# Two-layer transformer encoder with gated feed-forward, two-group attention and per-layer embeddings

A Trainium2 kernel in Tile, and a series of changes to it. Each change is traced through the code, then its result is given.

The kernel runs `DEPTH` layers; the printed stages are feed-forward blocks, a mixer with two groups of eight heads, and a gated per-layer embedding. The operands of `mm3` are cut into a high F32R part on the scalar engine and a low part on the vector engine, and `mm3` adds three of the four part products in PSUM. `Weights` streams 1024-column chunks through `wraw`, `whi` and `wlo` slots, and the residual stays in `x_sb`. `Pace` is a host-side clock that decides in which order the code issues instructions, while `can`, `take` and `give` keep count of the banks and scratch slots. On the chip, semaphores derived from the program order of tile accesses order the engines and DMAs.

## The inputs

The reference program's inputs, by name, type and shape:

~~~text
x: float32 [1, 256, 1024]
p: float32 [2, 1, 256, 256]
rel_bias: float32 [32, 16]
norm_ffn1: float32 [2, 1024]
ffn1_w_in: float32 [2, 1024, 5632]
ffn1_w_out: float32 [2, 2816, 1024]
norm_mix: float32 [2, 1024]
w_qkv: float32 [2, 1024, 2304]
q_norm_a: float32 [2, 64]
k_norm_a: float32 [2, 64]
q_norm_b: float32 [2, 64]
k_norm_b: float32 [2, 64]
sink_b: float32 [2, 8]
w_o: float32 [2, 1024, 1024]
norm_ffn2: float32 [2, 1024]
ffn2_w_in: float32 [2, 1024, 5632]
ffn2_w_out: float32 [2, 2816, 1024]
norm_ple: float32 [2, 1024]
w_ple_gate: float32 [2, 1024, 1024]
w_ple_proj: float32 [2, 256, 1024]
~~~

## The kernel

This version passes the check below. Parts that the changes do not touch are left out, as marked.

~~~python
import heapq
import math
from contextlib import ExitStack
import numpy as np
import concourse.bass as bass
import concourse.tile as tile
from concourse import mybir
from concourse._compat import with_exitstack
from concourse.masks import make_identity
F32 = mybir.dt.float32
F32R = mybir.dt.float32r
AF = mybir.ActivationFunctionType
ALU = mybir.AluOpType
AX = mybir.AxisListType
PSUM = bass.MemoryType.PSUM
DM, S, DEPTH, HD = 1024, 256, 2, 64
NHA, NHB, NKV = 8, 8, 2
NB, MAXD = 32, 1024
DFF = 2816
PLE = 256
EPS = 1e-6
NEG = -1e30
KD = DM // 128
FB = 256
NFB = DFF // FB
SCALE = HD ** -0.5
# ... lines 27 to 45 left out
QKV_BLOCKS = (("ka", 512, 512), ("qa", 0, 512), ("va", 1024, 512), ("kvb", 2048, 256), ("qb", 1536, 512))
def column_chunks(w, starts, width):
    blocks = [np.concatenate([w[:, :, c:c + width] for c in cols], axis=2) for cols in starts]
    v = np.stack(blocks, axis=1)
    cw = v.shape[-1]
    v = v.reshape(DEPTH, len(starts), KD * cw // 1024, 1024 // cw, 128, cw)
    return np.ascontiguousarray(v.transpose(0, 1, 2, 4, 3, 5)).reshape(DEPTH, len(starts), -1, 128, 1024)
def lay_out(inputs):
# ... lines 54 to 56 left out
    for name in ("ffn1", "ffn2"):
        starts = [(j * FB, DFF + j * FB) for j in range(NFB)]
        d[name + "_in"] = column_chunks(a[name + "_w_in"], starts, FB)
        d[name + "_out"] = a[name + "_w_out"].reshape(DEPTH, -1, 128, DM)
    d["qkv"] = np.concatenate([column_chunks(a["w_qkv"], [(c0,)], cw)[:, 0] for _, c0, cw in QKV_BLOCKS], axis=1)
    for name, w in (("wo", "w_o"), ("gate", "w_ple_gate"), ("ple", "w_ple_proj")):
        d[name] = a[w].reshape(DEPTH, -1, 128, DM)
    x = a["x"][0].reshape(2, 128, DM)
    d["x"] = x
    d["xT"] = a["x"][0].T.reshape(4, 2, 128, S).transpose(0, 2, 1, 3)
    d["pT"] = a["p"][:, 0].reshape(DEPTH, S, 2, 128).transpose(0, 3, 2, 1)
    g = [a[n].reshape(DEPTH * KD, 128) for n in ("norm_ffn1", "norm_mix", "norm_ffn2", "norm_ple")]
    g += [np.concatenate([a[n], a[n]], axis=1) for n in ("q_norm_a", "k_norm_a", "q_norm_b", "k_norm_b")]
    d["gains"] = np.concatenate(g).T
    d["sink"] = a["sink_b"].reshape(1, -1)
    d["bias"] = np.concatenate([a["rel_bias"], sel])
    d["distance"] = np.concatenate([onehot, masks])
    return {name: np.ascontiguousarray(v) for name, v in d.items()}
WARM = 20
XT_LOADED = (3.8, 6.0, 8.2, 10.3)
W_LOADED = ((4.5, 5.2), (6.7, 7.4), (8.9, 9.6), (11.0, 11.8))
X_LOADED = (14.4, 17.3)
ALIGN_CONST, ALIGN_SM = 8, 208
OUT_UNITS = [(j, kc, t) for j in range(NFB - 2) for kc in range(2) for t in range(2)]
OUT_BEHIND = {j: OUT_UNITS[-(-len(OUT_UNITS) * (j - 1) // (NFB - 1)):-(-len(OUT_UNITS) * j // (NFB - 1))] for j in range(1, NFB)}
OUT_LEFT = [(j, kc) for j in range(NFB - 2, NFB) for kc in range(2)]
COLUMN_GROUP = 8
class Pace:
    LAG, TO_PE, FROM_PE = 0.16, 0.1, 0.19
    def __init__(self):
        self.now = self.act_t = self.dve_t = self.pool_t = 0.0
        self.events, self.seq = [], 0
        self.due = {"act": [], "dve": []}
        self.fill = None
    def pe(self, cost, ready=0.0):
        self.now = max(self.now, ready + self.TO_PE) + cost
    def done(self):
        return self.now + self.FROM_PE
    def act(self, n, ready=0.0, sbuf=False, scale=False, total=False):
        self.act_t = max(self.act_t, ready) + 0.051 + n / 1200 + 0.042 * sbuf + 0.093 * (scale + total)
        return self.act_t + self.LAG
    def dve(self, n, ready=0.0, scale=False):
        self.dve_t = max(self.dve_t, ready) + (0.13 if scale else 0.069) + n / 960
        return self.dve_t + self.LAG
    def pool(self, n, ready=0.0):
        self.pool_t = max(self.pool_t, ready) + 0.3 + 0.165 * n
        return self.pool_t + self.LAG
    def at(self, t, fn, engine=None, prio=0):
        heapq.heappush(self.events, (t, self.seq, fn, engine, prio))
        self.seq += 1
    def check(self):
        busy = True
        while busy:
            busy = False
            while self.events and self.events[0][0] <= self.now:
                t, n, fn, engine, prio = heapq.heappop(self.events)
                if engine is None:
                    fn()
                else:
                    heapq.heappush(self.due[engine], (prio, t, n, fn))
            for engine, queue in self.due.items():
                if queue and (self.act_t if engine == "act" else self.dve_t) <= self.now + 0.5:
                    heapq.heappop(queue)[3]()
                    busy = True
        if self.fill:
            self.fill()
    def until(self, cond):
        self.check()
        while not cond():
            self.now += 0.05
            self.check()
class Weights:
    RAW, SPLIT = 4, 8
    def __init__(self, nc, pace, raw_pool, hi_pool, lo_pool):
        self.nc, self.pace = nc, pace
        self.raw_pool, self.hi_pool, self.lo_pool = raw_pool, hi_pool, lo_pool
        self.q, self.raw, self.parts, self.uses = [], {}, {}, []
        self.loaded = self.cut = self.at = self.free = 0
        self.load_t, self.arrived, self.after = 0.0, {}, {}
        self.issued = self.lowered = 0
        self.lo_due, self.when, self.freed = [], {}, {}
    def add(self, src, pieces, uses=2):
        self.q.append((src, pieces))
        self.uses.append(uses)
        return len(self.q) - 1
    def load(self, halves=False):
        raw = self.raw_pool.tile([128, 1024], F32, tag="wraw", name="wraw")
        self.raw[self.loaded] = raw
        for s in ((slice(0, 512), slice(512, 1024)) if halves else (slice(0, 1024),)):
            self.nc.sync.dma_start(out=raw[:, s], in_=self.q[self.loaded][0][:, s])
        self.load_t = max(self.load_t, self.pace.dve_t) + 1.5
        self.arrived[self.loaded] = self.load_t + 2.0
        for dst, src in self.after.pop(self.loaded, []):
            self.nc.sync.dma_start(out=dst, in_=src)
            self.load_t += 1.5 if self.loaded < 8 else 0.0
        self.loaded += 1
    def ready(self):
        return max(self.arrived.get((self.cut, self.at), self.arrived[self.cut]), self.freed.get(self.cut - self.SPLIT, 0.0))
    def piece(self):
        nc, pace = self.nc, self.pace
        if self.loaded <= self.cut:
            self.lows(self.issued - 1)
        raw, pieces = self.raw[self.cut], self.q[self.cut][1]
        if self.at == 0:
            hi = self.hi_pool.tile([128, 1024], F32R, tag="whi", name="whi")
            lo = self.lo_pool.tile([128, 1024], F32R, tag="wlo", name="wlo")
            self.parts[self.cut] = (hi, lo)
        hi, lo = self.parts[self.cut]
        n = 0
        while n < 512 and self.at < len(pieces):
            a, b, g = pieces[self.at]
            if g is None:
                nc.scalar.copy(hi[:, a:b], raw[:, a:b])
            else:
                nc.scalar.activation(hi[:, a:b], raw[:, a:b], AF.Copy, scale=g)
            done = pace.act(b - a, self.ready(), sbuf=True, scale=g is not None)
            def low(a=a, b=b, g=g, done=done, c=self.cut):
                if g is None:
                    nc.vector.tensor_tensor(out=lo[:, a:b], in0=raw[:, a:b], in1=hi[:, a:b].bitcast(F32), op=ALU.subtract)
                else:
                    nc.vector.scalar_tensor_tensor(
                        out=lo[:, a:b], in0=raw[:, a:b], scalar=g, in1=hi[:, a:b].bitcast(F32),
                        op0=ALU.mult, op1=ALU.subtract)
                self.when[c] = pace.dve(b - a, done, scale=g is not None)
            self.lo_due.append((self.cut, low))
            pace.at(done, lambda n=self.issued: self.lows(n), "dve", 5)
            self.issued += 1
            n += b - a
            self.at += 1
        if self.at == len(pieces):
            self.at = 0
            self.cut += 1
    def lows(self, n):
        while self.lowered <= n:
            c, low = self.lo_due.pop(0)
            low()
            self.lowered += 1
            if c < self.cut and not (self.lo_due and self.lo_due[0][0] == c):
                del self.raw[c]
                while self.loaded < min(len(self.q), c + 1 + self.RAW):
                    self.load()
    def pump(self):
        p = self.pace
        while self.cut < min(len(self.q), self.free + self.SPLIT):
# ... lines 201 to 206 left out
            self.piece()
    def get(self, c):
        while self.cut <= c:
            self.piece()
        n = sum(1 for d in self.lo_due if d[0] <= c)
        if n:
            self.lows(self.lowered + n - 1)
        return self.parts[c]
    def used(self, c):
        self.uses[c] -= 1
        self.freed[c] = self.pace.done()
        while self.free < len(self.q) and self.uses[self.free] == 0:
            self.parts.pop(self.free, None)
            self.free += 1
@with_exitstack
def encoder(ctx: ExitStack, tc, ins, out):
    nc = tc.nc
    P = 128
    const = ctx.enter_context(tc.tile_pool(name="const", bufs=1))
    wraw_p = ctx.enter_context(tc.tile_pool(name="wraw", bufs=Weights.RAW))
    whi_p = ctx.enter_context(tc.tile_pool(name="whi", bufs=Weights.SPLIT))
    wlo_p = ctx.enter_context(tc.tile_pool(name="wlo", bufs=Weights.SPLIT))
    act_p = ctx.enter_context(tc.tile_pool(name="actp", bufs=1))
    sm = ctx.enter_context(tc.tile_pool(name="sm", bufs=4))
    att = ctx.enter_context(tc.tile_pool(name="att", bufs=1))
    dram = ctx.enter_context(tc.tile_pool(name="dram", bufs=1, space=bass.MemoryType.DRAM))
    ps_acc = ctx.enter_context(tc.tile_pool(name="ps_acc", bufs=4, space=PSUM))
    ps_mm = ctx.enter_context(tc.tile_pool(name="ps_mm", bufs=2, space=PSUM))
    ps_tp = ctx.enter_context(tc.tile_pool(name="ps_tp", bufs=1, space=PSUM))
# ... lines 236 to 240 left out
    def can(kind):
        return slots[kind][turn[kind]] <= pace.now
    def take(kind, *tiles):
# ... lines 244 to 249 left out
        return tiles[0] if len(tiles) == 1 else tiles
    def give(tile, t=0.0):
        kind, k, _ = owner.pop(id(tile))
        slots[kind][k] = t
    def bank(kind):
        pool = {"acc": ps_acc, "mm": ps_mm}.get(kind, ps_tp)
        return take(kind, pool.tile([P, 512], F32, tag=kind, name=kind))
    def scratch(kind):
        return take(kind, sm.tile([P, 512], F32, tag=kind, name=kind, bufs=2))
    def when(fn, *kinds):
        def go():
            if all(can(kind) for kind in kinds):
                fn()
            else:
                pace.at(pace.now + 0.2, go)
        go()
    def new_acc():
        return [[bank("acc") for _ in range(2)] for _ in range(2)]
    W = Weights(nc, pace, wraw_p, whi_p, wlo_p)
    pace.fill = W.pump
    gains = const.tile([P, 72], F32, name="gains")
    const.tile([P, ALIGN_CONST], F32, name="align_const")
    def gain(n, i, k):
        c = 16 * n + 8 * i + k
        return gains[:, c:c + 1]
    def add_cols(src, cw, n, i, uses=2):
        nk = 1024 // cw
        return [W.add(src[c], [(k * cw, (k + 1) * cw, gain(n, i, nk * c + k)) for k in range(nk)], uses)
                for c in range(KD // nk)]
    def add_rows(src, g=None, uses=2):
        return W.add(src, [(0, 512, g), (512, 1024, g)], uses)
    def add_ffn(i, n, name):
# ... lines 282 to 292 left out
    for i in range(DEPTH):
# ... lines 294 to 302 left out
        plan.append(d)
    def mm(ps, lhsT, rhs, start, stop, ready=0.0):
        nc.tensor.matmul(ps, lhsT=lhsT, rhs=rhs, start=start, stop=stop)
        pace.pe(0.0125 + rhs.shape[-1] / 2400, ready)
    def mm3(ps, ah, al, wh, wl, first, last, ready=0.0):
        mm(ps, ah, wh, first, False, ready)
        mm(ps, ah, wl, False, False)
        mm(ps, al, wh, False, last)
    def unit_cols(ps, a, t, ids, c, cw, kks=None):
        nk = 1024 // cw
        pace.until(lambda: all(a.cell[t][k].get("lo") for k in range(c * nk, c * nk + nk)))
        kks = kks or range(nk)
        wh, wl = W.get(ids[c])
        for kk in kks:
            k = c * nk + kk
            s = slice(kk * cw, (kk + 1) * cw)
            mm3(ps[:, :cw], a.hi[t][:, k, :], a.lo[t][:, k, :], wh[:, s], wl[:, s], k == 0, k == KD - 1,
                max(W.when[ids[c]], a.cell[t][k]["lo"]))
            if kk == nk - 1:
                W.used(ids[c])
            pace.check()
    def unit_rows(acc, ah, al, c, first, last, ready):
        wh, wl = W.get(c)
        for n in range(2):
            s = slice(n * 512, (n + 1) * 512)
            mm3(acc[n], ah, al, wh[:, s], wl[:, s], first, last, max(W.when[c], ready))
            if n == 1:
                W.used(c)
            pace.check()
    def transposes(kind, blocks, ready=0.0):
        tp = bank(kind)
        for n, src in blocks:
            nc.tensor.transpose(tp[:, n * P:(n + 1) * P], src, ident)
            pace.pe(0.11, ready)
        return tp
    def with_bank(kind, t, fn):
        def go():
            if not can(kind):
                pace.at(pace.now + 0.1, go)
            else:
                fn()
        pace.at(t, go)
    def parts(hi, lo, src, n, scale=None, bank=None, then=None, ready=None, prio=1):
        cell = {}
        def high():
            if scale is None:
                nc.scalar.copy(hi, src)
            else:
                nc.scalar.activation(hi, src, AF.Copy, scale=scale)
            cell["hi"] = pace.act(n, ready, scale=scale is not None)
            pace.at(cell["hi"], low, "dve", prio)
        def low():
            if scale is None:
                nc.vector.tensor_tensor(out=lo, in0=src, in1=hi.bitcast(F32), op=ALU.subtract)
            else:
                nc.vector.scalar_tensor_tensor(out=lo, in0=src, scalar=scale, in1=hi.bitcast(F32), op0=ALU.mult, op1=ALU.subtract)
            cell["lo"] = pace.dve(n, cell["hi"], scale=scale is not None)
            if bank is not None:
                give(bank, cell["lo"])
            if then:
                then(cell["lo"])
        ready = pace.done() if ready is None else ready
        pace.at(ready, high, "act", prio)
        return cell
    def tile_L():
        return take("L", att.tile([P, 2, S], F32, tag="L", name="L", bufs=4))
    x_sb = const.tile([P, 2, DM], F32, name="x_sb")
    sm.tile([P, ALIGN_SM], F32, tag="align", name="align", bufs=1)
    xT_in = [tile_L() for _ in range(4)]
    nc.sync.dma_start(out=gains, in_=ins["gains"])
    for n in range(4):
        nc.sync.dma_start(out=xT_in[n], in_=ins["xT"][n])
        W.load(halves=True)
        W.arrived.update({(n, 0): W_LOADED[n][0], (n, 1): W_LOADED[n][1]})
    W.load_t = 11.0
    sink = const.tile([P, DEPTH, NHB], F32, name="sink")
    sk_in = ins["sink"]
    W.after = {4: [(x_sb[:, 0, :], ins["x"][0])], 5: [(x_sb[:, 1, :], ins["x"][1])]}
    W.after[8] = [(sink, bass.AP(sk_in.tensor, sk_in.offset, [[0, P], [NHB, DEPTH], [1, NHB]]))]
    minus_sink = const.tile([P, DEPTH, NHB], F32, name="minus_sink")
    rb = const.tile([NB + 2, NHA + NHB], F32, name="rb")
    oh_t = scratch("qn")
    oh = oh_t[:NB + 2, :]
    W.after[8] += [(rb, ins["bias"]), (oh, ins["distance"])]
    ident = const.tile([P, P], F32, name="ident")
    make_identity(nc, ident)
    half_t = const.tile([P, 16], F32, name="half_t")
    nc.vector.memset(half_t, -0.5)
    zero_t = const.tile([P, 64], F32, name="zero_t")
    nc.vector.memset(zero_t, 0.0)
    junk_t = const.tile([P, 1], F32, name="junk_t")
    gqk = const.tile([P, 2, DEPTH], F32, name="gqk")
    bias_d = dram.tile([16, 512], F32, name="bias_d")
# ... lines 396 to 413 left out
    xhl = const.tile([P, KD, 4, P], F32R, name="xhl")
    rms_b = const.tile([P, S], F32, name="rms_b")
    vah = const.tile([P, 2, 4, 3 * HD], F32R, name="vah")
    val = const.tile([P, 2, 4, 3 * HD], F32R, name="val")
    vbh = const.tile([P, 2, NKV, 3 * HD], F32R, name="vbh")
    vbl = const.tile([P, 2, NKV, 3 * HD], F32R, name="vbl")
    kah, kal = (const.tile([P, NHA // 2, 2, S], F32R, name=n) for n in ("kah", "kal"))
    kbh, kbl = (const.tile([P, 1, NKV, S], F32R, name=n) for n in ("kbh", "kbl"))
    def zero_pads():
        def zero(dst, dst_rows=slice(0, P)):
            shape = list(dst.shape)
            zeros = zero_t[dst_rows, 0:1] if len(shape) == 3 else zero_t
            nc.scalar.copy(dst, (zeros.unsqueeze(1) if len(shape) == 3 else zeros[:, None, None, :]).to_broadcast(shape))
            pace.act(math.prod(shape[1:]), pace.now, sbuf=True)
        pads = [v[:, :, :, HD:2 * HD] for v in (vah, val)]
        pads += [v[:, :, :, o:o + HD] for v in (vbh, vbl) for o in (0, 2 * HD)]
        for dst in pads:
            pace.at(pace.now, lambda dst=dst: zero(dst), "act", 9)
        for k in (kah, kal, kbh, kbl):
            for e in range(2):
                o = slice(HD * (1 - e), HD * (2 - e))
                pace.at(pace.now, lambda k=k, e=e, o=o: zero(k[o, :, e, :], o), "act", 9)
    class Acts:
        def __init__(self):
            self.hi = [xhl[:, :, t, :] for t in range(2)]
            self.lo = [xhl[:, :, 2 + t, :] for t in range(2)]
            self.r = [sm.tile([P, 1], F32, tag=f"r{t}", name=f"r{t}", bufs=2) for t in range(2)]
            self.cell = [[{}] * KD for _ in range(2)]
            self.has_r = [0.0, 0.0]
    def x_T(a, t, ready):
        def half(h):
            tp = transposes("op" if h else "tp", [(k, x_sb[:, t, (4 * h + k) * P:(4 * h + k + 1) * P]) for k in range(4)], ready[h])
            hv, lv = a.hi[t][:, 4 * h:4 * h + 4, :], a.lo[t][:, 4 * h:4 * h + 4, :]
            cell = parts(hv, lv, tp.rearrange("p (k q) -> p k q", q=P), 512, bank=tp,
                         then=(lambda _: pace.at(pace.now, lambda: stats(a, t))) if h else None)
            a.cell[t][4 * h:4 * h + 4] = [cell] * 4
        for h in range(2):
            with_bank("op" if h else "tp", ready[h], lambda h=h: half(h))
    def stats(a, t):
# ... lines 453 to 457 left out
        ss = sm.tile([P, 2], F32, tag="ss", name="ss")
        end = [0.0]
        def square(h):
            nc.scalar.activation(junk, x_sb[:, t, h * 512:(h + 1) * 512], AF.Square, accum_out=ss[:, h:h + 1])
            end[0] = pace.act(512, pace.now, sbuf=True, total=True)
            if h:
                pace.at(end[0], root, "dve", 1)
        def root():
            ms = sm.tile([P, 1], F32, tag="ms", name="ms")
            nc.vector.tensor_scalar(out=ms, in0=ss[:, 0:1], scalar1=ss[:, 1:2], scalar2=1.0 / DM, op0=ALU.add, op1=ALU.mult)
            nc.vector.tensor_scalar(out=ms, in0=ms, scalar1=EPS, scalar2=None, op0=ALU.add)
            t2 = pace.dve(64, end[0], scale=True)
            nc.gpsimd.tensor_tensor(out=a.r[t], in0=ms, in1=half_t[:, 0:1], op=ALU.pow)
            a.has_r[t] = pace.pool(1, t2)
        for h in range(2):
            pace.at(pace.now, lambda h=h: square(h), "act", 1)
    def first_acts():
        a = Acts()
        def quarter(n):
            ks = slice(2 * n, 2 * n + 2)
            hi, lo = (xhl[:, ks, 2 * m:2 * m + 2, :].rearrange("p k t q -> p k (t q)") for m in range(2))
            nc.scalar.copy(hi, xT_in[n])
            t1 = pace.act(512, XT_LOADED[n], sbuf=True)
            W.piece()
            W.piece()
            nc.vector.tensor_tensor(out=lo, in0=xT_in[n], in1=hi.bitcast(F32), op=ALU.subtract)
            cell = {"hi": t1, "lo": pace.dve(512, t1)}
            W.lows(W.issued - 1)
            give(xT_in[n])
            for t in range(2):
                a.cell[t][ks] = [cell] * 2
        for n in range(4):
            quarter(n)
        for t in range(2):
            pace.at(X_LOADED[t], lambda t=t: stats(a, t))
        return a
    def take_pt():
        return take("pt", *(att.tile([P, 2, S], F32R, tag=g, name=g, bufs=3) for g in ("pth", "ptl")))
    def table(fn):
        nc.scalar.activation(junk_t, half_t[:, 0:1], fn)
        pace.act(1500, pace.now)
    def ffn(a, ids, first=False):
        ids_in, ids_out = ids
        acc, hT, hs, made = [], {}, {}, {}
        half_r = [sm.tile([P, 1], F32, tag=f"hr{t}", name=f"hr{t}", bufs=2) for t in range(2)]
        has = {}
        def slot(j):
            if j not in hT:
                hT[j] = take_pt()
            return hT[j]
        def evac(t, ps, ts, done=None):
# ... lines 509 to 522 left out
            pace.at(t1, prod, "dve", 1)
        def first_evac(t, ps):
            if a.has_r[t]:
                evac(t, ps, [0, 1] if t else [], pace.now)
            else:
                pace.at(pace.now + 0.1, lambda: first_evac(t, ps))
        def h_T(ts, ready):
            hh, hl = slot(0)
            tp = transposes("acc", [(2 * kc + t, hs[0][:, t, kc * P:(kc + 1) * P]) for t in ts for kc in range(2)], ready)
            give(hs[0])
            cell = parts(hh, hl, tp.rearrange("p (k q) -> p k q", k=2), 512, bank=tp)
            made.update({(0, 0): cell, (0, 1): cell})
# ... lines 535 to 549 left out
            def copied():
                nc.scalar.copy(rms_b, rb[:, :S])
                has["r"] = pace.act(S, p0)
                give(rb, has["r"])
# ... lines 554 to 580 left out
        def product(j, kc, g_ps, u_ps):
# ... lines 582 to 585 left out
            def gate():
# ... lines 587 to 591 left out
                pace.at(t2, lambda: other_sum(t2), "dve", 1)
            def gate_sum(t1):
                nc.vector.tensor_tensor(out=g, in0=g_ps[:, S:], in1=g, op=ALU.add)
                give(g_ps, pace.dve(S, t1))
                nc.vector.tensor_tensor(out=g, in0=g, in1=rms_b, op=ALU.mult)
                t3 = pace.dve(S, has["r"])
                pace.at(t3, lambda: act(t3), "act", 1)
            def other_sum(t2):
                nc.vector.tensor_tensor(out=u, in0=u_ps[:, S:], in1=u, op=ALU.add)
                give(u_ps, pace.dve(S, t2))
            def act(t1):
                nc.scalar.activation(g, g, AF.Silu)
                t2 = pace.act(S, t1, sbuf=True)
                pace.at(t2, lambda: prod(t2), "dve", 1)
            def prod(t2):
                nc.vector.tensor_tensor(out=u, in0=u, in1=g, op=ALU.mult)
                t3 = pace.dve(S, t2)
                split(t3)
            def split(t3):
                if j not in hT and not can("pt"):
                    pace.at(pace.now + 0.1, lambda: split(t3))
                    return
                hh, hl = slot(j)
                made[j, kc] = parts(hh[:, kc, :], hl[:, kc, :], u, S, ready=t3, then=lambda end: give(gu))
            pace.at(p0, gate, "act", 1)
        def out_unit(j, kc, t):
# ... lines 618 to 623 left out
            unit_rows(acc[t], hh[:, kc, q], hl[:, kc, q], ids_out[j, kc],
                      j == 0 and kc == 0, j == NFB - 1 and kc == 1, made[j, kc]["lo"])
            if t == 1 and kc == 1:
                give(hh)
        def x_update(t):
            r = []
            for n in range(2):
                xs = x_sb[:, t, n * 512:(n + 1) * 512]
                nc.vector.scalar_tensor_tensor(out=xs, in0=acc[t][n], scalar=half_r[t], in1=xs, op0=ALU.mult, op1=ALU.add)
                r.append(pace.dve(512, pace.done()))
                give(acc[t][n], r[-1])
            return r
        ps = []
        pace.at(pace.now, lambda: spread(0))
        if first:
            ps = [bank("acc") for t in range(2)]
            for k in range(KD):
                for t in range(2):
                    unit_cols(ps[t], a, t, ids_in[0], k // 2, 512, [k % 2])
                    if k == KD - 1:
                        first_evac(t, ps[t])
        else:
            for t in range(2):
                pace.until(lambda: can("acc"))
                ps.append(bank("acc"))
                for c in range(4):
                    unit_cols(ps[t], a, t, ids_in[0], c, 512)
                evac(t, ps[t], [0, 1] if t else [])
        for j in range(1, NFB):
            columns(j)
# ... lines 654 to 660 left out
            out_unit(j, kc, 1)
        x_T(nxt, 1, x_update(1))
        return nxt
    def bias_tile(h):
        w = att.tile([P, 384], F32, tag="bias", name="bias", bufs=3)
        nc.sync.dma_start(out=w, in_=bass.AP(bias_d.tensor, bias_d.offset + h * 512, [[1, P], [1, 384]]))
        return w
    def mixers(i, a, d):
        r2 = [None, None]
        qah = att.tile([P, 4, S], F32R, tag="qah", name="qah")
        qal = att.tile([P, 4, S], F32R, tag="qal", name="qal")
        qbh = att.tile([P, 4, S], F32R, tag="qbh", name="qbh")
        qbl = att.tile([P, 4, S], F32R, tag="qbl", name="qbl")
        oth = att.tile([P, 8, S], F32R, tag="oth", name="oth")
        otl = att.tile([P, 8, S], F32R, tag="otl", name="otl")
        ready = {}
        def head_T(key, ps, t, nh, perm, scale, dst):
            npair, w = nh // 2, nh * HD
            pace.until(lambda: can("sq"))
            sq = scratch("sq")
            ss = sm.tile([P, 8], F32, tag="hss", name="hss", bufs=6)
            rs = sm.tile([P, 8], F32, tag="hrs", name="hrs", bufs=6)
            p0 = pace.done()
            def square():
                nc.scalar.activation(sq[:, :w], ps[:, :w], AF.Square)
                t1 = pace.act(w, p0)
                pace.at(t1, lambda: roots(t1), "dve", 1)
            def roots(t1):
                if r2[t] is None:
                    r2[t] = sm.tile([P, 1], F32, tag=f"rr{t}", name=f"rr{t}", bufs=2)
                    nc.vector.scalar_tensor_tensor(out=r2[t], in0=a.r[t], scalar=1.0 / HD, in1=a.r[t], op0=ALU.mult, op1=ALU.mult)
                nc.vector.tensor_reduce(out=ss[:, :nh], in_=sq[:, :w].rearrange("p (h d) -> p h d", d=HD), axis=AX.X, op=ALU.add)
                nc.vector.tensor_scalar(out=ss[:, :nh], in0=ss[:, :nh], scalar1=r2[t], scalar2=EPS, op0=ALU.mult, op1=ALU.add)
                give(sq)
                t2 = pace.dve(w + 130, t1)
                nc.gpsimd.tensor_tensor(out=rs[:, :nh], in0=ss[:, :nh], in1=half_t[:, :nh], op=ALU.pow)
                t3 = pace.pool(nh, t2)
                pace.at(t3, lambda: when(lambda: normed(t3, scratch("qn")), "qn"))
            def normed(t3, qn):
                pace.at(pace.now, lambda: norm(t3, qn), "dve", 1)
            def norm(t3, qn):
                rr = sm.tile([P, 8], F32, tag="hrr", name="hrr", bufs=6)
                nc.vector.tensor_scalar(out=rr[:, :nh], in0=rs[:, :nh], scalar1=a.r[t], scalar2=None, op0=ALU.mult)
                src = ps[:, :w].rearrange("p (h d) -> p h d", d=HD)
                if perm:
                    for f in range(2):
                        nc.vector.tensor_tensor(
                            out=qn[:, :w].rearrange("p (r f d) -> p r f d", f=2, d=HD)[:, :, f, :],
                            in0=src[:, f * npair:(f + 1) * npair, :],
                            in1=rr[:, f * npair:(f + 1) * npair].unsqueeze(2).to_broadcast([P, npair, HD]), op=ALU.mult)
                else:
                    nc.vector.tensor_tensor(
                        out=qn[:, :w].rearrange("p (h d) -> p h d", d=HD), in0=src,
                        in1=rr[:, :nh].unsqueeze(2).to_broadcast([P, nh, HD]), op=ALU.mult)
                t4 = pace.dve(w + 200, t3)
                give(ps, t4 + 0.8)
                with_bank("tp", t4 + 0.8, lambda: finish(qn, t4))
            def finish(qn, t4):
                tp = transposes("tp", [(c, qn[:, c * P:(c + 1) * P]) for c in range(npair)], t4)
                give(qn)
                q = slice(t * P, (t + 1) * P)
                src = tp.rearrange("p (c q) -> p c q", q=P)[:, :npair, :]
                if key[0] == "q":
                    parts(dst[0][:, :, q], dst[1][:, :, q], src, npair * P, scale, bank=tp, then=lambda end: ready.update({(key, t): end}))
                    return
                for e in range(2):
                    o = slice(HD * e, HD * (e + 1))
                    parts(dst[0][o, :, e, q], dst[1][o, :, e, q], src[o], npair * P, bank=tp if e else None,
                          then=(lambda end: ready.update({(key, t): end})) if e else None)
            pace.at(p0, square, "act", 1)
        def have(*keys):
            return all(ready.get((key, t), 1e9) + pace.TO_PE <= pace.now for key in keys for t in range(2))
        def block(name, kind, cw, evac, split=False):
            ids = d[name]
            n = len(ids)
            ps = []
            if split:
                order = [(c, t) for t in range(2) for c in range(n)]
            else:
                order = [(c, t) for c in range(n) for t in range(2)]
            for c, t in order:
                if c == 0:
                    pace.until(lambda: can(kind))
                    ps.append(bank(kind))
                unit_cols(ps[t], a, t, ids, c, cw)
                if c == n - 1:
                    evac(ps[t], t)
                yield
        def run(gen):
            for _ in gen:
                pass
        def evac_va(ps, t):
            src = ps.rearrange("p (c e d) -> p c e d", e=2, d=HD)
            def done(end):
                give(ps, end)
                ready["va", t] = end
            for e in range(2):
                o = slice(2 * HD * e, 2 * HD * e + HD)
                parts(vah[:, t, :, o], val[:, t, :, o], src[:, :, e, :], 256, a.r[t], then=done if e else None)
        def evac_kvb(ps, t):
            parts(vbh[:, t, :, HD:2 * HD], vbl[:, t, :, HD:2 * HD],
                  ps[:, 2 * HD:4 * HD].rearrange("p (v d) -> p v d", d=HD), 128, a.r[t])
            head_T("kb", ps, t, NKV, False, None, (kbh, kbl))
        run(block("ka", "mm", 512, lambda ps, t: head_T("ka", ps, t, NHA, False, None, (kah, kal)), split=True))
        table(AF.Exp)
        run(block("qa", "acc", 512, lambda ps, t: head_T("qa", ps, t, NHA, False, gqk[:, 0, i:i + 1], (qah, qal))))
        bias = {h: bias_tile(h) for h in range(2)}
        ahead = {}
        def qk(h):
            if h < NHA:
                c, e = h // 2, h % 2
                ops = qah[:, c, :], qal[:, c, :], kah[:, c, e, :], kal[:, c, e, :]
            else:
                v, r = (h - NHA) // 4, (h - NHA) % 4
                ops = qbh[:, r, :], qbl[:, r, :], kbh[:, 0, v, :], kbl[:, 0, v, :]
            sp = bank("acc" if h < NHA else "mm")
            for t in range(2):
                q = slice(t * P, (t + 1) * P)
                mm3(sp[:, t * S:(t + 1) * S], ops[0][:, q], ops[1][:, q], ops[2], ops[3], True, True)
            if h + 2 < NHA + NHB:
                bias[h + 2] = bias_tile(h + 2)
            b0 = bias.pop(h)[:, :]
            L = tile_L()
            nm = sm.tile([P, 2], F32, tag="nm", name="nm", bufs=4)
            sums = sm.tile([P, 3], F32, tag="sums", name="sums", bufs=4)
            p0 = pace.done()
            sk = nsink = None
            if h >= NHA:
                sk, nsink = (s[:, i, h - NHA:h - NHA + 1] for s in (sink, minus_sink))
            def logits():
                for t in range(2):
                    nb = bass.AP(b0.tensor, b0.offset + 255 + 128 * t, [list(b0.ap[0]), [-1, S]])
                    nc.vector.tensor_tensor_reduce(
                        out=L[:, t, :], in0=sp[:, t * S:(t + 1) * S], in1=nb, scale=-1.0, scalar=3.0e38 if sk is None else nsink,
                        op0=ALU.add, op1=ALU.min, accum_out=nm[:, t:t + 1])
                t1 = pace.dve(580, p0)
                give(sp, t1)
                pace.at(t1, lambda: exps(0, t1), "act", 3)
            def exps(t, t1):
                nc.scalar.activation(L[:, t, :], L[:, t, :], AF.Exp, bias=nm[:, t:t + 1], scale=-1.0, accum_out=sums[:, t:t + 1])
                t2 = pace.act(S, t1, sbuf=True, scale=True, total=True)
                if t == 0:
                    pace.at(pace.now, lambda: exps(1, t1), "act", 3)
                elif sk is None:
                    pace.at(t2, lambda: scales(None, t2), "dve", 2)
                else:
                    es = sm.tile([P, 2], F32, tag="es", name="es", bufs=4)
                    nc.scalar.activation(es, nm, AF.Exp, bias=sk)
                    t2 = pace.act(2, 0.0, sbuf=True, scale=True)
                    pace.at(t2, lambda: scales(es, t2), "dve", 2)
            def scales(es, t2):
                if es is not None:
                    nc.vector.tensor_tensor(out=sums[:, :2], in0=sums[:, :2], in1=es, op=ALU.add)
                ri = sm.tile([P, 2], F32, tag="ri", name="ri", bufs=4)
                nc.vector.reciprocal(ri, sums[:, :2])
                t3 = pace.dve(20 if es is None else 90, t2)
                nc.vector.tensor_scalar(out=L[:, 1, :], in0=L[:, 1, :], scalar1=ri[:, 1:2], scalar2=None, op0=ALU.mult)
                t4 = pace.dve(128, 0.0, scale=True)
                def other():
                    nc.scalar.activation(L[:, 0, :], L[:, 0, :], AF.Copy, scale=ri[:, 0:1])
                    ahead[h] = (L, max(t4, pace.act(S, t3, sbuf=True, scale=True)))
                pace.at(t3, other, "act", 2)
            pace.at(p0, logits, "dve", 3)
        def p_T(h, kind):
            L, ready = ahead[h]
            tp = transposes(kind, [(2 * kc + t, L[:, t, kc * P:(kc + 1) * P]) for t in range(2) for kc in range(2)], ready)
            give(L)
            ph, pl = take_pt()
            ahead[h] = (ph, pl, parts(ph, pl, tp.rearrange("p (k q) -> p k q", k=2), 512, bank=tp, prio=1))
        pair_bank = [None]
        def pv(h):
# ... lines 832 to 836 left out
            def v(n, kc):
                if h < NHA:
                    return (vah, val)[n][:, kc, c, HD * e:HD * e + 2 * HD]
                return (vbh, vbl)[n][:, kc, (h - NHA) // 4, HD * (1 - e):HD * (1 - e) + 2 * HD]
            for kc in range(2):
                mm(op, v(0, kc), ph[:, kc, :], e == 0 and kc == 0, False, cell["hi"])
                mm(op, v(1, kc), ph[:, kc, :], False, False)
            for kc in range(2):
                mm(op, v(0, kc), pl[:, kc, :], False, e == 1 and kc == 1, cell["lo"])
            give(ph)
            if e == 1:
                parts(oth[:, c, :], otl[:, c, :], op, 256, bank=pair_bank[0], prio=0, then=lambda end: ready.update({("o", c): end}))
        acc = []
        def wo(c, t):
            if not acc:
                pace.until(lambda: max(slots["acc"]) <= pace.now)
                acc.extend(new_acc())
            pace.until(lambda: ("o", c) in ready)
            q = slice(t * P, (t + 1) * P)
            unit_rows(acc[t], oth[:, c, q], otl[:, c, q], d["wo"][c], c == 0, c == 7, ready["o", c])
        pe = []
        ple = [att.tile([P, DM], F32, tag=f"ple{t}", name="ple") for t in range(2)]
        def embed():
            pr = ple[1][:, 512:]
            nc.sync.dma_start(out=pr.rearrange("q (k c) -> q k c", k=2), in_=ins["pT"][i])
            pe.extend((oth[:, 4:6, :], otl[:, 4:6, :]))
            pace.at(pace.now + 4.0, lambda: parts(
                pe[0], pe[1], pr.rearrange("p (k q) -> p k q", k=2), 512, ready=pace.now, then=lambda end: ready.update(pe=end)))
        def ple_unit(t, n):
            pace.until(lambda: "pe" in ready)
            pace.until(lambda: can("acc"))
            ps = bank("acc")
            for kc in range(2):
                wh, wl = W.get(d["ple"][kc])
                s, q = slice(n * 512, (n + 1) * 512), slice(t * P, (t + 1) * P)
                mm3(ps, pe[0][:, kc, q], pe[1][:, kc, q], wh[:, s], wl[:, s], kc == 0, kc == 1,
                    max(ready["pe"], W.when[d["ple"][kc]]))
                W.used(d["ple"][kc])
                pace.check()
            nc.scalar.copy(ple[t][:, n * 512:(n + 1) * 512], ps)
            give(ps, pace.act(512, pace.done()))
        def filler():
            yield from block("va", "mm", 512, evac_va)
            yield from block("kvb", "acc", 256, evac_kvb)
            embed()
            yield from block("qb", "mm", 512, lambda ps, t: head_T("qb", ps, t, NHB, True, gqk[:, 1, i:i + 1], (qbh, qbl)))
            for t in range(2):
                for n in range(2):
                    ple_unit(t, n)
                    yield
        nh = NHA + NHB
        fill = filler()
        outs = [(c, t) for c in range(4) for t in range(2)] + [(4, 0), (5, 0), (4, 1), (6, 0)]
        nqk = nT = nv = 0
        last_qk = -9.0
        exhausted = False
        while nv < nh:
            if nv < nT and ahead[nv][2].get("lo", 1e9) <= pace.now and (nv >= NHA or have("va")) and (nv % 2 or can("op")):
                pv(nv)
                nv += 1
                pace.check()
                continue
            kind = next((k for k in ("tp", "mm" if acc else "acc") if can(k)), None)
# ... lines 900 to 943 left out
        return nxt, ple
    def gate(a, ids, ple, final):
        table(AF.Sigmoid)
        groups = {}
        def unit(k, t, some=None):
# ... lines 949 to 957 left out
            for n in some or range(len(groups[t])):
# ... lines 959 to 963 left out
                pace.check()
        def x_update(t, n, ends, then):
            ps, lo, hi = groups[t][n]
            cs, w = slice(lo, hi), hi - lo
# ... lines 968 to 1009 left out
def kernel(**inputs):
# ... lines 1011 to 1014 left out
    for name, a in lay_out(inputs).items():
        arrays[f"in_{name}_dram"] = a
        ins[name] = nc.dram_tensor(f"in_{name}_dram", a.shape, F32, kind="ExternalInput").ap()
    out = nc.dram_tensor("out_0_dram", (1, S, DM), F32, kind="ExternalOutput").ap()
# ... lines 1019 to 1023 left out
~~~

## The check

Each version is built for the chip and then run in the instruction-level simulator with its race detector on. The run must end, and the outputs must be finite and agree with the reference within bounds. A version can fail by a data race (a PSUM bank conflict among them), a semaphore race, a deadlock, NaN or inf, wrong values, a read of memory that it has not written, or a refusal by the build. The simulator fills memory that was never written with NaN and refuses most reads of bytes that still belong to an earlier tile. Tile gives a tile its slot at its first write; tiles of one tag take their slots in the order in which the code first writes them, while other ready work may be reordered; a deadlock over slots is found when the kernel is built.

## Change 1, to the kernel above

~~~diff
--- before.py
+++ after.py
@@ -429,7 +429,7 @@
         pads += [v[:, :, :, o:o + HD] for v in (vbh, vbl) for o in (0, 2 * HD)]
         for dst in pads:
             pace.at(pace.now, lambda dst=dst: zero(dst), "act", 9)
-        for k in (kah, kal, kbh, kbl):
+        for k in (kal, kbl):
             for e in range(2):
                 o = slice(HD * (1 - e), HD * (2 - e))
                 pace.at(pace.now, lambda k=k, e=e, o=o: zero(k[o, :, e, :], o), "act", 9)
@@ -667,12 +667,11 @@
         return w
     def mixers(i, a, d):
         r2 = [None, None]
-        qah = att.tile([P, 4, S], F32R, tag="qah", name="qah")
-        qal = att.tile([P, 4, S], F32R, tag="qal", name="qal")
-        qbh = att.tile([P, 4, S], F32R, tag="qbh", name="qbh")
-        qbl = att.tile([P, 4, S], F32R, tag="qbl", name="qbl")
+        qa = att.tile([P, 4, 2, S], F32R, tag="qa", name="qa")
+        qb = att.tile([P, 4, 2, S], F32R, tag="qb", name="qb")
         oth = att.tile([P, 8, S], F32R, tag="oth", name="oth")
         otl = att.tile([P, 8, S], F32R, tag="otl", name="otl")
+        ple = [att.tile([P, DM], F32, tag=f"ple{t}", name="ple") for t in range(2)]
         ready = {}
         def head_T(key, ps, t, nh, perm, scale, dst):
             npair, w = nh // 2, nh * HD
@@ -720,13 +719,22 @@
                 give(qn)
                 q = slice(t * P, (t + 1) * P)
                 src = tp.rearrange("p (c q) -> p c q", q=P)[:, :npair, :]
-                if key[0] == "q":
-                    parts(dst[0][:, :, q], dst[1][:, :, q], src, npair * P, scale, bank=tp, then=lambda end: ready.update({(key, t): end}))
-                    return
-                for e in range(2):
-                    o = slice(HD * e, HD * (e + 1))
-                    parts(dst[0][o, :, e, q], dst[1][o, :, e, q], src[o], npair * P, bank=tp if e else None,
-                          then=(lambda end: ready.update({(key, t): end})) if e else None)
+                spare = (ple[0][:, :512], ple[0][:, 512:]) if t else (oth[:, 6:8, :], otl[:, 6:8, :])
+                hi, lo = ((x if t else x.bitcast(F32).rearrange("p a q -> p (a q)")).rearrange("p (c q) -> p c q", q=P)[:, :npair, :]
+                          for x in spare)
+                def move(part, dst, rows, e):
+                    o, other = slice(HD * rows, HD * (rows + 1)), slice(HD * e, HD * (e + 1))
+                    nc.sync.dma_start(out=dst[o, :, e, q].bitcast(F32), in_=part[other])
+                def moved(end):
+                    for e in range(2):
+                        move(hi, dst[0], e, e)
+                        if key[0] == "q":
+                            move(lo, dst[0], 1 - e, e)
+                        else:
+                            move(hi, dst[0], 1 - e, e)
+                            move(lo, dst[1], e, e)
+                    ready[key, t] = end + 4.0
+                parts(hi.bitcast(F32R), lo.bitcast(F32R), src, npair * P, scale, bank=tp, then=moved)
             pace.at(p0, square, "act", 1)
         def have(*keys):
             return all(ready.get((key, t), 1e9) + pace.TO_PE <= pace.now for key in keys for t in range(2))
@@ -763,20 +771,21 @@
             head_T("kb", ps, t, NKV, False, None, (kbh, kbl))
         run(block("ka", "mm", 512, lambda ps, t: head_T("ka", ps, t, NHA, False, None, (kah, kal)), split=True))
         table(AF.Exp)
-        run(block("qa", "acc", 512, lambda ps, t: head_T("qa", ps, t, NHA, False, gqk[:, 0, i:i + 1], (qah, qal))))
+        run(block("qa", "acc", 512, lambda ps, t: head_T("qa", ps, t, NHA, False, gqk[:, 0, i:i + 1], (qa,))))
         bias = {h: bias_tile(h) for h in range(2)}
         ahead = {}
         def qk(h):
             if h < NHA:
                 c, e = h // 2, h % 2
-                ops = qah[:, c, :], qal[:, c, :], kah[:, c, e, :], kal[:, c, e, :]
+                qs, khs, kls = qa[:, c, e, :], kah[:, c, e, :], kal[:, c, e, :]
             else:
                 v, r = (h - NHA) // 4, (h - NHA) % 4
-                ops = qbh[:, r, :], qbl[:, r, :], kbh[:, 0, v, :], kbl[:, 0, v, :]
+                qs, khs, kls = qb[:, r, v, :], kbh[:, 0, v, :], kbl[:, 0, v, :]
             sp = bank("acc" if h < NHA else "mm")
             for t in range(2):
                 q = slice(t * P, (t + 1) * P)
-                mm3(sp[:, t * S:(t + 1) * S], ops[0][:, q], ops[1][:, q], ops[2], ops[3], True, True)
+                mm(sp[:, t * S:(t + 1) * S], qs[:, q], khs, True, False)
+                mm(sp[:, t * S:(t + 1) * S], qs[:, q], kls, False, True)
             if h + 2 < NHA + NHB:
                 bias[h + 2] = bias_tile(h + 2)
             b0 = bias.pop(h)[:, :]
@@ -855,7 +864,6 @@
             q = slice(t * P, (t + 1) * P)
             unit_rows(acc[t], oth[:, c, q], otl[:, c, q], d["wo"][c], c == 0, c == 7, ready["o", c])
         pe = []
-        ple = [att.tile([P, DM], F32, tag=f"ple{t}", name="ple") for t in range(2)]
         def embed():
             pr = ple[1][:, 512:]
             nc.sync.dma_start(out=pr.rearrange("q (k c) -> q k c", k=2), in_=ins["pT"][i])
@@ -879,7 +887,7 @@
             yield from block("va", "mm", 512, evac_va)
             yield from block("kvb", "acc", 256, evac_kvb)
             embed()
-            yield from block("qb", "mm", 512, lambda ps, t: head_T("qb", ps, t, NHB, True, gqk[:, 1, i:i + 1], (qbh, qbl)))
+            yield from block("qb", "mm", 512, lambda ps, t: head_T("qb", ps, t, NHB, True, gqk[:, 1, i:i + 1], (qb,)))
             for t in range(2):
                 for n in range(2):
                     ple_unit(t, n)
~~~

The change packs the high and low query parts into `qa` and `qb`, fills both halves of `kah` and `kbh`, and stages the parts in `oth`, `otl` and `ple[0]` before DMAs move them. Two things are to be checked: whether `ple_unit` writes `ple[0]` only after the last staged parts there are moved, and whether the two matmuls in `qk` sum exactly the products that `mm3` summed.

In `filler`, the last unit of `block("qb", ...)` calls `head_T("qb", ps, 1, ...)`, and the next step is `ple_unit(0, 0)`. `head_T` only queues its work: `square`, `roots`, the pool `pow`, `norm`, then `finish` at `t4 + 0.8`. On the `Pace` clock these add 0.19, 0.64, 0.90, 1.78, 0.97 and 0.8, more than 5.2 in all. `ple_unit` waits for `"pe" in ready` and `can("acc")`, and neither involves `("qb", 1)`. Its six 512-column matmuls cost 1.4, and its `nc.scalar.copy` into `ple[0][:, :512]` is issued at once.

The copy therefore precedes the staging in program order. `parts` then writes the query parts of tokens 128 to 255 over it, through `spare = (ple[0][:, :512], ple[0][:, 512:])`. The mixer returns `ple[0]` with finite query values where the embedding of tokens 0 to 127 belongs.

In `qk`, slot `e` of `qa` holds the high part in its own half and the low part in the other. `kah` holds the high key in both halves, and `kal` the low key beside zeros. The two matmuls give high·high plus low·high, then high·low, exactly the products of `mm3`. The corrupted `ple[0]` makes the output wrong.

Verdict: it gives wrong values.

Result: the version gave wrong values.

~~~text
output 0 (1, 256, 1024): relative error 1.023e+00 (under 2e-2 is asked for); farthest at (0, 9, 435): -29.10356903076172 for 15.685304641723633
~~~

## Change 2, to the kernel above

~~~diff
--- before.py
+++ after.py
@@ -429,7 +429,7 @@
         pads += [v[:, :, :, o:o + HD] for v in (vbh, vbl) for o in (0, 2 * HD)]
         for dst in pads:
             pace.at(pace.now, lambda dst=dst: zero(dst), "act", 9)
-        for k in (kah, kal, kbh, kbl):
+        for k in (kal, kbl):
             for e in range(2):
                 o = slice(HD * (1 - e), HD * (2 - e))
                 pace.at(pace.now, lambda k=k, e=e, o=o: zero(k[o, :, e, :], o), "act", 9)
~~~

The change limits the second loop of `zero_pads` to `kal` and `kbl`, so `kah` and `kbh` are no longer zeroed there. Two things are to be checked: whether every row of `kah` and `kbh` that `qk` passes to a matmul has been written, and whether the rows outside a head's own half contribute nothing to that head's scores.

`kah` is `[P, NHA // 2, 2, S]`. For key "ka", `finish` writes `dst[0][o, :, e, q]` with `o = slice(HD * e, HD * (e + 1))`: rows 0 to 63 of slot 0 and rows 64 to 127 of slot 1. The complementary rows, `slice(HD * (1 - e), HD * (2 - e))`, were the work of `zero`, whose loop now names only `kal` and `kbl`. `qk(0)` takes `kah[:, c, e, :]` with c = 0 and e = 0, all 128 partitions, and the first matmul of `mm3` uses it as `rhs`. Rows 64 to 127 of that slot have no writer, so head 0 reads unwritten memory. `kbh` has the same hole, but it is met only from head 8 on.

The second place rests on the same rows. `qah[:, c, :]` is filled on all 128 partitions, head 2c in the lower half and head 2c + 1 in the upper. As the Trainium skill's page "TensorE: Matmul & The Clock Gate" states, a matmul computes `lhsT.T @ rhs`, so the sum runs over every partition. The other head's query rows are multiplied by whatever those key rows hold. A chip would add leftover bytes to the scores, so the fault is real there too.

Verdict: it reads memory that it has not written, or goes out of bounds.

Result: the version read memory that it had not written, or went out of bounds.

~~~text
RuntimeError: Attempt to read data for sbuf tensor kah_157 (id: 31) accessed memory that's partially uninitialized
~~~

## Change 3, to the kernel above

This one passes the check and is taken as given; later changes start from it.

~~~diff
--- before.py
+++ after.py
@@ -429,7 +429,7 @@
         pads += [v[:, :, :, o:o + HD] for v in (vbh, vbl) for o in (0, 2 * HD)]
         for dst in pads:
             pace.at(pace.now, lambda dst=dst: zero(dst), "act", 9)
-        for k in (kah, kal, kbh, kbl):
+        for k in (kal, kbl):
             for e in range(2):
                 o = slice(HD * (1 - e), HD * (2 - e))
                 pace.at(pace.now, lambda k=k, e=e, o=o: zero(k[o, :, e, :], o), "act", 9)
@@ -667,10 +667,8 @@
         return w
     def mixers(i, a, d):
         r2 = [None, None]
-        qah = att.tile([P, 4, S], F32R, tag="qah", name="qah")
-        qal = att.tile([P, 4, S], F32R, tag="qal", name="qal")
-        qbh = att.tile([P, 4, S], F32R, tag="qbh", name="qbh")
-        qbl = att.tile([P, 4, S], F32R, tag="qbl", name="qbl")
+        qa = att.tile([P, 4, 2, S], F32R, tag="qa", name="qa")
+        qb = att.tile([P, 4, 2, S], F32R, tag="qb", name="qb")
         oth = att.tile([P, 8, S], F32R, tag="oth", name="oth")
         otl = att.tile([P, 8, S], F32R, tag="otl", name="otl")
         ready = {}
@@ -720,13 +718,22 @@
                 give(qn)
                 q = slice(t * P, (t + 1) * P)
                 src = tp.rearrange("p (c q) -> p c q", q=P)[:, :npair, :]
-                if key[0] == "q":
-                    parts(dst[0][:, :, q], dst[1][:, :, q], src, npair * P, scale, bank=tp, then=lambda end: ready.update({(key, t): end}))
-                    return
-                for e in range(2):
-                    o = slice(HD * e, HD * (e + 1))
-                    parts(dst[0][o, :, e, q], dst[1][o, :, e, q], src[o], npair * P, bank=tp if e else None,
-                          then=(lambda end: ready.update({(key, t): end})) if e else None)
+                hi, lo = pt = take_pt()
+                hi, lo = (x.rearrange("p a q -> p (a q)").rearrange("p (c q) -> p c q", q=P)[:, :npair, :] for x in pt)
+                def move(part, dst, rows, e):
+                    o, other = slice(HD * rows, HD * (rows + 1)), slice(HD * e, HD * (e + 1))
+                    nc.sync.dma_start(out=dst[o, :, e, q].bitcast(F32), in_=part[other].bitcast(F32))
+                def moved(end):
+                    for e in range(2):
+                        move(hi, dst[0], e, e)
+                        if key[0] == "q":
+                            move(lo, dst[0], 1 - e, e)
+                        else:
+                            move(hi, dst[0], 1 - e, e)
+                            move(lo, dst[1], e, e)
+                    ready[key, t] = end + 4.0
+                    give(pt[0], end + 4.0)
+                parts(hi, lo, src, npair * P, scale, bank=tp, then=moved)
             pace.at(p0, square, "act", 1)
         def have(*keys):
             return all(ready.get((key, t), 1e9) + pace.TO_PE <= pace.now for key in keys for t in range(2))
@@ -763,20 +770,21 @@
             head_T("kb", ps, t, NKV, False, None, (kbh, kbl))
         run(block("ka", "mm", 512, lambda ps, t: head_T("ka", ps, t, NHA, False, None, (kah, kal)), split=True))
         table(AF.Exp)
-        run(block("qa", "acc", 512, lambda ps, t: head_T("qa", ps, t, NHA, False, gqk[:, 0, i:i + 1], (qah, qal))))
+        run(block("qa", "acc", 512, lambda ps, t: head_T("qa", ps, t, NHA, False, gqk[:, 0, i:i + 1], (qa,))))
         bias = {h: bias_tile(h) for h in range(2)}
         ahead = {}
         def qk(h):
             if h < NHA:
                 c, e = h // 2, h % 2
-                ops = qah[:, c, :], qal[:, c, :], kah[:, c, e, :], kal[:, c, e, :]
+                qs, khs, kls = qa[:, c, e, :], kah[:, c, e, :], kal[:, c, e, :]
             else:
                 v, r = (h - NHA) // 4, (h - NHA) % 4
-                ops = qbh[:, r, :], qbl[:, r, :], kbh[:, 0, v, :], kbl[:, 0, v, :]
+                qs, khs, kls = qb[:, r, v, :], kbh[:, 0, v, :], kbl[:, 0, v, :]
             sp = bank("acc" if h < NHA else "mm")
             for t in range(2):
                 q = slice(t * P, (t + 1) * P)
-                mm3(sp[:, t * S:(t + 1) * S], ops[0][:, q], ops[1][:, q], ops[2], ops[3], True, True)
+                mm(sp[:, t * S:(t + 1) * S], qs[:, q], khs, True, False)
+                mm(sp[:, t * S:(t + 1) * S], qs[:, q], kls, False, True)
             if h + 2 < NHA + NHB:
                 bias[h + 2] = bias_tile(h + 2)
             b0 = bias.pop(h)[:, :]
@@ -879,7 +887,7 @@
             yield from block("va", "mm", 512, evac_va)
             yield from block("kvb", "acc", 256, evac_kvb)
             embed()
-            yield from block("qb", "mm", 512, lambda ps, t: head_T("qb", ps, t, NHB, True, gqk[:, 1, i:i + 1], (qbh, qbl)))
+            yield from block("qb", "mm", 512, lambda ps, t: head_T("qb", ps, t, NHB, True, gqk[:, 1, i:i + 1], (qb,)))
             for t in range(2):
                 for n in range(2):
                     ple_unit(t, n)
~~~

## Change 4, on top of change 3

~~~diff
--- before.py
+++ after.py
@@ -671,6 +671,7 @@
         qb = att.tile([P, 4, 2, S], F32R, tag="qb", name="qb")
         oth = att.tile([P, 8, S], F32R, tag="oth", name="oth")
         otl = att.tile([P, 8, S], F32R, tag="otl", name="otl")
+        ple = [att.tile([P, DM], F32, tag=f"ple{t}", name="ple") for t in range(2)]
         ready = {}
         def head_T(key, ps, t, nh, perm, scale, dst):
             npair, w = nh // 2, nh * HD
@@ -718,11 +719,12 @@
                 give(qn)
                 q = slice(t * P, (t + 1) * P)
                 src = tp.rearrange("p (c q) -> p c q", q=P)[:, :npair, :]
-                hi, lo = pt = take_pt()
-                hi, lo = (x.rearrange("p a q -> p (a q)").rearrange("p (c q) -> p c q", q=P)[:, :npair, :] for x in pt)
+                spare = (ple[0][:, :512], ple[0][:, 512:]) if t else (oth[:, 6:8, :], otl[:, 6:8, :])
+                hi, lo = ((x if t else x.bitcast(F32).rearrange("p a q -> p (a q)")).rearrange("p (c q) -> p c q", q=P)[:, :npair, :]
+                          for x in spare)
                 def move(part, dst, rows, e):
                     o, other = slice(HD * rows, HD * (rows + 1)), slice(HD * e, HD * (e + 1))
-                    nc.sync.dma_start(out=dst[o, :, e, q].bitcast(F32), in_=part[other].bitcast(F32))
+                    nc.sync.dma_start(out=dst[o, :, e, q].bitcast(F32), in_=part[other])
                 def moved(end):
                     for e in range(2):
                         move(hi, dst[0], e, e)
@@ -732,8 +734,7 @@
                             move(hi, dst[0], 1 - e, e)
                             move(lo, dst[1], e, e)
                     ready[key, t] = end + 4.0
-                    give(pt[0], end + 4.0)
-                parts(hi, lo, src, npair * P, scale, bank=tp, then=moved)
+                parts(hi.bitcast(F32R), lo.bitcast(F32R), src, npair * P, scale, bank=tp, then=moved)
             pace.at(p0, square, "act", 1)
         def have(*keys):
             return all(ready.get((key, t), 1e9) + pace.TO_PE <= pace.now for key in keys for t in range(2))
~~~

The change stages the parts made in `finish` in `oth[:, 6:8, :]`, `otl[:, 6:8, :]` and `ple[0]` instead of `take_pt` tiles, and adds an earlier allocation of `ple` in `mixers`. Two things are to be checked: whether `pv` writes those columns of `oth` and `otl` only after the staged parts are moved, and whether the same holds for the writes of `ple_unit` to `ple[0]`.

For t = 0 the parts go to columns 6 and 7 of `oth` and `otl`. `low` returns the "tp" bank in the same call that runs `moved`, and `ps_tp` has `bufs=1`, so each stage's DMAs are issued before the next `finish` starts. Sixteen heads fill eight columns in pairs, which leaves columns 6 and 7 to heads 12 to 15. Their scores read `qb[:, r, v, :]` with v = 1, which the last of these moves fill. The writes of `pv` come after the staged parts there are moved.

For t = 1 the parts go to `ple[0]`. The later `ple = [...]` line stays and rebinds the name before the "qb" block runs, so the `finish` calls of that block and `ple_unit` use the same later tile. The last unit of the "qb" block calls `head_T`, which queues `square`, `roots`, the pool `pow`, `norm` and `finish`; `finish` falls more than 5.2 later on the `Pace` clock. The next step of `filler` is `ple_unit(0, 0)`, which waits for "pe" and "acc" but not for `("qb", 1)`. After six matmuls costing 1.4 it issues its copy into `ple[0][:, :512]`.

The copy thus comes first in program order, and `parts` then overwrites it with query parts of tokens 128 to 255. `mixers` returns that `ple[0]` as the embedding of tokens 0 to 127, finite but wrong.

Verdict: it gives wrong values.

Result: the version gave wrong values.

~~~text
output 0 (1, 256, 1024): relative error 1.023e+00 (under 2e-2 is asked for); farthest at (0, 9, 435): -29.10356903076172 for 15.68549919128418
~~~
